# A change to a kernel

A Trainium2 kernel in raw Bass. Each change is traced through the code before it is run; then its result is given, and at the end why.

## The inputs

From the reference program:

~~~python
D_MODEL = 1024
BATCH = 1
SEQ = 256
DEPTH = 1
SB_HEADS = 8
SB_HEAD_DIM = 64
SB_WIDTH = SB_HEADS * SB_HEAD_DIM
SB_BLOCK = 128
POOL_WINDOWS = (2, 4, 8, 16)
POOL_GROUPS = 4
POOL_GROUP_DIM = 64
POOL_WIDTH = POOL_GROUPS * POOL_GROUP_DIM
GM_GROUPS = 4
GM_GROUP_DIM = 64
GM_WIDTH = GM_GROUPS * GM_GROUP_DIM
GM_CHUNK = 128
N_BRANCH = 3
D_FF = 4 * D_MODEL
RMS_EPS = 1e-6
IN_SIZES = (SB_WIDTH, SB_WIDTH, SB_WIDTH, POOL_WIDTH, GM_WIDTH, GM_WIDTH, N_BRANCH * D_MODEL)
D_IN = sum(IN_SIZES)
IN_SPLITS = tuple(int(s) for s in np.cumsum(IN_SIZES)[:-1])
DEPTH_2 = 2
N_MIXERS = 2
N_CONV_LAYERS = (DEPTH_2 + 1) // 2
N_ATTN_LAYERS = DEPTH_2 // 2
N_HEADS = 16
HEAD_DIM = D_MODEL // N_HEADS
MOBA_BLOCK = 256
MOBA_TOP_K = 3
Q_CHUNK = 64
CONV_WIDTH = 31
D_FF_2 = 4 * D_MODEL
N_MOD = 6
EPS = 1e-6
_drawn_inputs = setup_inputs
def setup_inputs(seed=0):
    out = dict(first_inputs(seed))
    for name, value in second_inputs(seed + 1).items():
        if name != "x":
            out[name + "_2"] = value
    return out
def setup_inputs(seed=0):
    import zlib
    import numpy as np
    out = dict(_drawn_inputs(seed))
    spreads = {}
    factors = {'gm_gain': 4.664,
     'b_spatial': 3.01,
     'mix_norm_g_2': 3.805,
     'conv_b_in_2': 8.0,
     'conv_dw_b_2': 8.0,
     'conv_ln_g_2': 4.692,
     'conv_ln_b_2': 8.0,
     'conv_b_out_2': 8.0,
     'attn_q_norm_g_2': 8.0,
     'attn_k_norm_g_2': 8.0}
    for name, (base, spread) in spreads.items():
        noise = np.random.default_rng([zlib.crc32(name.encode()), seed]).standard_normal(out[name].shape)
        drawn = base * np.exp(spread * noise) if base else spread * noise
        out[name] = __import__('jax').numpy.asarray(drawn.astype(out[name].dtype))
    for name, factor in factors.items():
        out[name] = (out[name] * factor).astype(out[name].dtype)
    return out
~~~

## The kernel

This version passes the check below. Parts that the changes do not touch are left out, as marked.

~~~python
from contextlib import ExitStack
import numpy as np
import concourse.bass as bass
from concourse import mybir
ALU = mybir.AluOpType
ACT = mybir.ActivationFunctionType
AX = mybir.AxisListType
F32 = mybir.dt.float32
F32R = mybir.dt.float32r
I32 = mybir.dt.int32
P = 128
SEQ = 256
TT = SEQ // P
D = 1024
KT = D // P
UNIT = 2048
RING = 4
EPS = 1e-6
RSQRT_MAGIC = 1597463007.0
HD = 64
SB_HEADS = 8
AT_HEADS = 16
TAPS = 31
PAD = TAPS - 1
SCALE = HD ** -0.5
# ... lines 26 to 33 left out
U_QKV, U_WO = 105, 117
# ... lines 35 to 71 left out
def build_kernel(nc, x, w_in, w_pool, pool_scale, gm_gain, w_spatial, b_spatial, w_br_sb, w_br_pool,
# ... lines 73 to 78 left out
    with ctx:
# ... lines 80 to 94 left out
        hi = place("hi", [P, RING, UNIT], F32R)
        lo = place("lo", [P, RING, UNIT], F32R)
        X = place("X", [P, TT, D])
        hTh = place("hTh", [P, KT, SEQ], F32R)
        hTl = place("hTl", [P, KT, SEQ], F32R)
# ... lines 100 to 104 left out
        stat = place("stat", [P, 352])
        zero_r = place("zero_r", [P, P], F32R)
        qk_gain = place("qk_gain", [P, 2])
# ... lines 108 to 159 left out
        Qs = big("Qs", 0, [P, TT, D])
        Ks = big("Ks", 8192, [P, TT, D])
        Vs = big("Vs", 16384, [P, TT, D])
        aS = hid_area("aS", 0, [P, 4, 2, 384])
        aT = big("aT", 24576, [P, 2, 2, 384])
        qT2 = ada_area("qT2", 0, [P, KT, SEQ])
        kT2 = ada_area("kT2", 8192, [P, KT, SEQ])
        ps = ctx.enter_context(nc.psum_tensor("ps", [P, 8, 512], F32))
        ident = cst[:, C_ID:C_ID + P]
# ... lines 169 to 173 left out
        dist = cst[:, C_DIST:C_DIST + 3 * P]
# ... lines 175 to 182 left out
        lo_made = sem("lo_made")
        used = sem("used")
# ... lines 185 to 224 left out
        hT_hi = sem("hT_hi")
        hT_lo = sem("hT_lo")
# ... lines 227 to 278 left out
        qk_kept = sem("qk_kept")
        qk_sq = sem("qk_sq")
        qk_ss = sem("qk_ss")
        qk_n = sem("qk_n")
        qk_tr = sem("qk_tr")
        qk_T = sem("qk_T")
        s_z = sem("s_z")
        s_arg = sem("s_arg")
        s_max = sem("s_max")
        s_exp = sem("s_exp")
        s_recip = sem("s_recip")
        s_p = sem("s_p")
        s_tr = sem("s_tr")
        s_pT = sem("s_pT")
        s_o = sem("s_o")
# ... lines 294 to 300 left out
        def split_lo(dve, n, slot, turn=False):
# ... lines 302 to 306 left out
        def act_step(act, u, j=None):
            act.wait_ge(used, u + 1)
            if not isinstance(u, int) or u + RING < N_UNITS:
                split_hi(act, u + RING, slot_of(u, j))
        def dve_step(dve, u, j=None, turn=False):
            if not isinstance(u, int) or u + RING < N_UNITS:
                split_lo(dve, u + RING, slot_of(u, j), turn)
        def slot_of(u, j):
            return (u if j is None else j) % RING
        def load(sp, n, src, j=None):
# ... lines 317 to 323 left out
        def unit_w(pe, u, j, act_h, act_l, k0, bank, first, nk=4):
            slot = slot_of(u, j)
            pe.wait_ge(lo_made, u + 1)
            wh = hi[:, slot].rearrange("p (k n) -> p k n", k=nk)
            wl = lo[:, slot].rearrange("p (k n) -> p k n", k=nk)
# ... lines 329 to 337 left out
        def unit_w_by_k(pe, units, k0, banks, fill, nk=4):
# ... lines 339 to 360 left out
        def unit_x_by_k(pe, u, k0, outs, fill):
            pe.wait_ge(lo_made, u + 1)
            wh = hi[:, slot_of(u, None)].rearrange("p (k n) -> p k n", k=4)
            wl = lo[:, slot_of(u, None)].rearrange("p (k n) -> p k n", k=4)
# ... lines 365 to 374 left out
        def mm(pe, o, lhs, rhs, start=False):
            return nc.tensor.matmul(o, lhs, rhs, start=start, stop=False, skip_group_check=True)
        def unit_x(pe, u, j, act_h, act_l, k0, outs, first, nk=4, cols=512, final=False, need=None, tail=None):
            slot = slot_of(u, j)
            pe.wait_ge(lo_made, u + 1)
            wh = hi[:, slot].rearrange("p (k n) -> p k n", k=nk)
            wl = lo[:, slot].rearrange("p (k n) -> p k n", k=nk)
            def products(o, tt, n, start, need=None):
                t = slice(tt * P, (tt + 1) * P)
                for k in range(nk):
                    if need is not None:
                        pe.wait_ge(hT_lo, need + k0 + k + 1)
                    mm(pe, o, act_h[:, k0 + k, t], wh[:, k, n], start and k == 0)
                    mm(pe, o, act_l[:, k0 + k, t], wh[:, k, n])
                    last = mm(pe, o, act_h[:, k0 + k, t], wl[:, k, n])
                return last
            if tail is not None:
                products(outs(0, 0), 0, slice(0, cols), first).then_inc(tile0_done, 1)
                products(outs(1, 0)[:, 0:SEQ], 1, slice(0, SEQ), first).then_inc(tile1_half, 1)
                products(ps[:, tail, 0:SEQ], 1, slice(SEQ, cols), True).then_inc(used, 1)
                return
            parts = UNIT // nk // cols
            for tt in range(TT):
                for c in range(parts):
                    last = products(outs(tt, c), tt, slice(c * cols, (c + 1) * cols), first,
                                    need if tt == 0 and c == 0 else None)
                if final and tt == 0:
                    last.then_inc(tile0_done, 1)
            last.then_inc(used, 1)
        def unit_by_tile(pe, u, k0):
            slot = slot_of(u, None)
            pe.wait_ge(lo_made, u + 1)
            wh = hi[:, slot].rearrange("p (k n) -> p k n", k=2)
            wl = lo[:, slot].rearrange("p (k n) -> p k n", k=2)
# ... lines 409 to 418 left out
        ROW_BANK = (3, 3, 3, 3, 3, 5)
        WARM_BANK = (2, 6, 2, 2, 5, 3)
        TAIL_BANK = (None, None, 6, 5, 3, 5)
# ... lines 422 to 435 left out
        def merged_act(act, fill, b):
            for k in range(KT):
                act.wait_ge(tr_done, 4 * fill + k // 2 + 1)
                nc.scalar.activation(hTh[:, k], tr_bank(k), ACT.Identity, bias=0.0,
                                     scale=1.0).then_inc(hT_hi, 1)
# ... lines 441 to 463 left out
        def hT_act(act, norm, bias=None):
# ... lines 465 to 467 left out
            for k in range(KT):
# ... lines 469 to 471 left out
                if bias is None:
                    ins = nc.scalar.activation(hTh[:, k], whole[:, k], ACT.Copy)
                else:
                    ins = nc.scalar.activation(hTh[:, k], whole[:, k], ACT.Identity, bias=bias(k))
# ... lines 476 to 480 left out
        def hT_dve(dve, norm, b, scale, bias=None):
            bank = ps[:, ROW_BANK[norm], 0:SEQ]
# ... lines 483 to 487 left out
            for kk in range(KT):
# ... lines 489 to 495 left out
                if bias is None:
                    ins = nc.vector.tensor_tensor(hTl[:, kk], whole[:, kk], hTh[:, kk].bitcast(F32),
                                                  ALU.subtract)
                else:
                    ins = nc.vector.scalar_tensor_tensor(out=hTl[:, kk], in0=whole[:, kk], scalar=bias(kk),
# ... lines 501 to 506 left out
        def link(dve, ins):
            links["dve"] += 1
            ins.then_inc(dve_chain, 1)
            dve.wait_ge(dve_chain, links["dve"])
# ... lines 511 to 540 left out
        def ss_col(post, c, tt=0, n=1):
            at = 4 * post + 2 * c + tt
            return stat[:, at:at + n]
        def rstd_col(post, tt=0, n=1):
            at = 8 + 2 * post + tt
            return stat[:, at:at + n]
        def first_col(post, tt, n=1):
            at = 32 + 2 * post + tt
            return stat[:, at:at + n]
        PART_SS = stat[:, 36:37]
# ... lines 551 to 574 left out
        def norm_act(act, norm, free, bias=None):
            def square_x(tt, c):
                nc.scalar.activation(junk_act[:, tt, c], halves(X, tt)[c], ACT.Square,
                                     scale=D ** -0.5, accum_out=ss_col(0, c, tt)).then_inc(ss_act, 1)
# ... lines 579 to 592 left out
            else:
# ... lines 594 to 603 left out
                nc.scalar.activation(junk_act[:, 1, 1, 0:SEQ], X[:, 1, 512:768], ACT.Square,
                                     scale=D ** -0.5, accum_out=PART_SS).then_inc(ss_act, 1)
# ... lines 606 to 614 left out
        def norm_dve(dve, norm, scale=None, between=lambda: None):
# ... lines 616 to 648 left out
        def stay_warm(n, bank=7, by=None):
            for _ in range(n):
                nc.tensor.matmul(ps[:, bank, 0:P], ident if by is None else by, ident if by is None else by,
                                 start=True, stop=True)
# ... lines 653 to 683 left out
        def y_bank(tt, c, base=0):
            return ps[:, base + 2 * tt + c]
# ... lines 686 to 695 left out
        def post_act(act, which, last):
            nc.scalar.preload_act_table_set(LN_EXP)
            for tt, c in QUARTERS:
# ... lines 699 to 701 left out
                nc.scalar.activation(junk_act[:, tt, c], y_bank(tt, c), ACT.Square,
                                     scale=D ** -0.5, accum_out=ss_col(1, c, tt)).then_inc(ss_post, 1)
# ... lines 704 to 731 left out
        def gated_dve(dve, which, last, row, scale=None, base=0, between=lambda: None):
# ... lines 733 to 759 left out
        def keep_row(act, layer, i):
            act.wait_ge(row_bc, 2 * layer + i + 1)
            nc.scalar.activation((row_a, row_b)[i][:], pair(6).rearrange("p b n -> p (b n)"),
                                 ACT.Copy).then_inc(row_kept, 1)
        def hid(t, c):
            return t[:, 4 * (c % 2):4 * (c % 2) + 4]
        def mlp_pe(pe, m):
# ... lines 767 to 774 left out
            def first(u, j, kept):
# ... lines 776 to 778 left out
            def second(par_, u, j, chunk, after=(None, None), final=False):
                pe.wait_ge(hid_lo, chunk)
                for h in range(2):
                    unit_x(pe, u + h, j + h, hid(hidh, par_), hid(hidl, par_), 0,
                           lambda tt, c, h=h: y_bank(tt, h), False, final=final and h == 1,
                           tail=TAIL_BANK[2 * m + 1] if final and h == 1 else None)
# ... lines 785 to 809 left out
        def mlp_act(act, m):
# ... lines 811 to 814 left out
            def hi_of(par_, chunk):
                act.wait_ge(sq_done, chunk + 1)
                nc.scalar.activation(hid(hidh, par_).rearrange("p k n -> p (k n)"), sqr[:],
                                     ACT.Copy).then_inc(hid_hi, 1)
            act_step(act, u0)
            act.wait_ge(used, u0 + 2)
# ... lines 821 to 823 left out
            def body(u, s, js, chunk):
                for j in js:
                    if j % 4 == 1 and j < len(js) - 1:
                        act.wait_ge(used, u + (j + 1))
# ... lines 828 to 846 left out
        ADA_MID = [(11, 0, 11), (12, 1, 6)]
# ... lines 848 to 856 left out
        def mid_load(pool, q, h):
            at = 2 * q + h
            _, layer, c = ADA_MID[q]
            pool.wait_ge(ada_step, STEPS_BEFORE_MID + 4 * at - (0 if at else 4))
            src = rows3(ada_w_2[layer])[:, 4 * h:4 * h + 4, c * 512:c * 512 + 512]
            pool.dma_start(ada_raw[:, 0], src).then_inc(mid_landed, 16)
        def ada_load(sp, chunk, h):
            number, layer, c = chunk
            sp.wait_ge(ada_step, number * 8 + (4 * h + 4))
            src = rows3(ada_w_2[layer])[:, 4 * h:4 * h + 4, bass.ds(c * 512, 512)]
            sp.dma_start(ada_raw[:, h], src).then_inc(ada_landed[h], 16)
# ... lines 868 to 881 left out
        def ada_half(dve, number, h, rows, acc):
            for k in range(4):
                step = number * 8 + (8 + 4 * h + k)
                w, s = rows[:, k], cond[:, 4 * h + k:4 * h + k + 1]
                if h == 0 and k == 0:
                    ins = nc.vector.tensor_scalar(acc[:], w, s, None, ALU.mult)
                else:
                    dve.wait_ge(ada_step, step)
                    ins = nc.vector.scalar_tensor_tensor(out=acc[:], in0=w, scalar=s, in1=acc[:],
                                                         op0=ALU.mult, op1=ALU.add)
                ins.then_inc(ada_step, 1)
# ... lines 893 to 895 left out
        def ada_keep(dve, chunk, bank=6):
# ... lines 897 to 899 left out
            nc.vector.tensor_tensor(modT[:, at], ps[:, bank, 0:4], ada_bT[:, at], ALU.add).then_inc(ada_kept, 1)
# ... lines 901 to 938 left out
        def mlp_sp(sp, m, w1, w2, ada_free):
            u0 = U_MLP[m]
            v1, v2 = rows3(w1), rows3(w2)
            def first(n, j, c, h):
# ... lines 943 to 952 left out
            for h in range(2):
                first(u0 + 2 + h, u0 + 2 + h, 1, h)
            for h in range(2):
                second(u0 + 4 + h, u0 + 4 + h, 0, h)
            with nc.sync.Fori(0, 3, 1) as i:
                n, s = 8 * i + (u0 + 6), u0 + 6
                for j in range(8):
                    c = 2 * i + (2, 1, 3, 2)[j // 2]
                    (first, second)[j // 2 % 2](n + j, s + j, c, j % 2)
# ... lines 962 to 967 left out
        qsq = big("qsq", 24576, [P, TT, 512])
        PAIRS = AT_HEADS // 2
        query_tiles = (slice(0, P), slice(P, 384))
        softmax_rows = [(i, c) for c in query_tiles for i in range(2)]
        def s_col(pair_, j, n):
            at = 320 + 16 * (pair_ % 2) + j
            return stat[:, at:at + n]
# ... lines 975 to 986 left out
        def taps_in(c):
            return taps_landed[c % 3], 16 * N_TAP_DMAS * (c // 3 + 1)
        def conv_lo(dve, k):
            dve.wait_ge(cs_y, k + 1)
            dve.wait_ge(hT_hi, 32 + k + 1)
            nc.vector.tensor_tensor(hTl[:, k], cxc[:, k], hTh[:, k].bitcast(F32),
                                    ALU.subtract).then_inc(hT_lo, 1)
        def chunk_bank(g):
# ... lines 995 to 1000 stand in the diff
            for name, src in which:
                at, n = PARAMS[name]
                if at < P:
                    v = src.rearrange("a (k p) -> (a k) p", p=P)
                    eng.dma_start(prow[at:at + n, 0], v).then_inc(landed, 16)
        def parameters_landed(eng):
            eng.wait_ge(par_in[0], 16 * 5)
            eng.wait_ge(par_in_pool, 16 * (N_PAR_DMAS[0] - 5))
        block = ctx.enter_context(nc.Block())
        @block.sync
        def _(sp):
            sp.dma_start(cst[:, 0:P], consts[:, 0:P]).then_inc(ident_in, 16)
            for tt in range(TT):
                sp.dma_start(X[:, tt], x[0, tt * P:(tt + 1) * P, :]).then_inc(x_in[tt], 16)
# ... lines 1015 to 1017 left out
            def misc_loads():
# ... lines 1019 to 1021 left out
                for g in range(4):
                    r = slice(HD * (g % 2), HD * (g % 2) + HD)
                    sp.dma_start(bsp[r, g // 2], b_spatial[0, g].partition_broadcast(HD)).then_inc(misc_in, 16)
                    sp.dma_start(wpd[r, g // 2, r], w_pool[0, g]).then_inc(misc_in, 16)
                for i, g in enumerate((attn_q_norm_g_2, attn_k_norm_g_2)):
                    for half in range(2):
                        sp.dma_start(qk_gain[HD * half:HD * half + HD, i:i + 1],
                                     g.rearrange("a d -> d a")).then_inc(qk_gain_in, 16)
            win = rows3(w_in[0])
            for c in range(4):
                for h in range(2):
# ... lines 1033 to 1043 left out
                    elif 2 * c + h >= 5:
# ... lines 1045 to 1109 left out
            for tt in range(TT):
                sp.wait_ge(x_ver, 2 * 5 + tt + 1)
                sp.dma_start(out[0, tt * P:(tt + 1) * P, :], X[:, tt]).then_inc(out_sem, 16)
            sp.wait_ge(out_sem, 32)
        @block.tensor
        def _(pe):
# ... lines 1116 to 1118 left out
            def first_parameters():
                parameters_landed(pe)
                nc.tensor.transpose(ps[:, 0, 0:N_MISC], prow[0:N_MISC, 0],
                                    ident[0:N_MISC, 0:N_MISC]).then_inc(par_tr, 1)
# ... lines 1123 to 1160 left out
            def suffix(h):
# ... lines 1162 to 1167 left out
                mm(pe, ps[:, 6, SEQ:384], tri, t[:, SEQ:384]).then_inc(sfx_done, 1)
            def values(h):
# ... lines 1170 to 1176 left out
                mm(pe, ps[r, 7, at + P:at + SEQ], vS[:, 1, v], a[:, SEQ:384]).then_inc(av_done, 1)
            for s in range(12):
                g = s // 2
                bank = chunk_bank(g)
# ... lines 1181 to 1226 left out
            def square(first, b, between):
                for c in range(2):
                    if c:
                        between()
                    for h in range(2):
# ... lines 1232 to 1234 left out
                        unit_x(pe, first + 2 * c + h, None, hTh, hTl, 4 * h,
                               lambda tt, _, c=c: y_bank(tt, c), h == 0, final=h == 1)
            def square_by_rows(first, b):
                for h in range(2):
                    for c in range(2):
                        unit_x(pe, first + 2 * h + c, None, hTh, hTl, 4 * h,
                               lambda tt, _, c=c: y_bank(tt, c), h == 0, need=8 * b if c == 0 else None,
                               tail=TAIL_BANK[2] if c == 1 and h == 1 else None)
# ... lines 1243 to 1251 left out
            def conv_in(c):
# ... lines 1253 to 1258 left out
                for h in range(2):
                    unit_w(pe, units[h], None, hTh, hTl, 0, chunk_bank(c) + h, True, nk=8)
            def conv(c):
                pe.wait_ge(*taps_in(c))
                for kk in range(2):
                    pe.wait_ge(sel_made, 2 * c + kk + 1)
                    for q in range(TAP_GROUPS):
                        for j in range(STRIPS):
                            last = mm(pe, ps[CH * j:CH * j + CH, 4 + c, kk * SEQ:(kk + 1) * SEQ],
                                      dw_sel[:, kk, q, j], taps4[:, c % 3, kk, j, 4 * q:4 * q + SEQ], q == 0)
                    last.then_inc(conv_pe, 1)
            def moments(c):
                for k in (2 * c, 2 * c + 1):
                    pe.wait_ge(cs_xc, k + 1)
                    mm(pe, ps[:, 4, 0:SEQ], ones, cacc[:, k], k == 0)
                for k in (2 * c, 2 * c + 1):
                    pe.wait_ge(cs_sq, k + 1)
                    last = mm(pe, ps[:, 4, SEQ:2 * SEQ], ones, cxc[:, k])
# ... lines 1277 to 1287 left out
            for k in range(2):
                last = mm(pe, ps[:, 4, 0:SEQ], ones, cacc[:, k], k == 0)
# ... lines 1290 to 1295 left out
            moments(1)
            pe.wait_ge(ada_kept, MID_FIRST + 2 + 1)
            conv(3)
            moments(2)
            moments(3).then_inc(cs_sum, 1)
            stay_warm(30)
            square_by_rows(U_COUT, 4)
            norm_pe(pe, 3)
# ... lines 1304 to 1387 stand in the diff
        def _(act):
            parameters_in(act, PAR_SRC[:5], par_in[0])
            nc.scalar.preload_act_table_set(LN_EXP)
            norm_act(act, 0, None)
            for n in range(2, RING):
                split_hi(act, n, n)
            act.wait_ge(par_ok, 1)
            nc.scalar.activation(cond[:, 8:16], par("c", 0, 8), ACT.Sigmoid).then_inc(cond_sig, 1)
            act_step(act, 0)
            act_step(act, 1)
            nc.scalar.activation(qT[:].rearrange("p k n -> p (k n)"),
                                 pair(0).rearrange("p b n -> p (b n)"), ACT.Copy).then_inc(qkv_kept, 1)
            for u in range(2, 8):
                act_step(act, u)
            act.wait_ge(ada_step, 8 + 8 * 2)
            nc.scalar.activation(vS[:], pair(4), ACT.Copy).then_inc(qkv_kept, 1)
            def gelu(x, dst):
                nc.scalar.activation(dst, x, ACT.Gelu_apprx_tanh).then_inc(gelu_done, 1)
            nc.scalar.preload_act_table_set(GELUS)
            act.wait_ge(pad_ok, 1)
            nc.scalar.activation(pp[:, :, 16:16 + SEQ], ps[:, 0].rearrange("p (k n) -> p k n", k=2),
                                 ACT.Copy).then_inc(p_kept, 1)
            gelu(ps[:, 1], gu[:].rearrange("p k n -> p (k n)"))
            act_step(act, 8)
            gelu(ps[:, 2], gv[:].rearrange("p t n -> p (t n)"))
            nc.scalar.preload_act_table_set("natural_log_exp_and_others")
            def softplus(h):
# ... lines 1415 to 1420 left out
                nc.scalar.activation(t, ps[:, 4 + h % 2, 0:384], ACT.Abs, scale=SCALE).then_inc(abs_done, 1)
                act.wait_ge(abs_done, h + 1)
                link_act(act, nc.scalar.activation(t, t, ACT.Exp, scale=-1.0))
                nc.scalar.activation(t, t, ACT.Ln, bias=1.0).then_inc(soft_done, 1)
            def o_split(k, bank, cols):
                nc.scalar.activation(hidh[:, k], ps[:, bank, cols], ACT.Copy).then_inc(o_hi, 1)
            for s in range(12):
                if s == 11:
                    act.wait_ge(used, U_GATE + 12)
                    nc.scalar.activation(gate[:, 5], pair(chunk_bank(5)), ACT.Copy).then_inc(gate_kept, 1)
                act_step(act, U_GATE + s)
                if s < SB_HEADS:
                    softplus(s)
                if 1 <= s < SB_HEADS + 1:
# ... lines 1435 to 1437 left out
                    nc.scalar.activation(a, a, ACT.Exp).then_inc(a_done, 1)
# ... lines 1439 to 1442 left out
                if s % 2 and s < 11:
                    g = s // 2
                    nc.scalar.activation(gate[:, g], pair(chunk_bank(g)), ACT.Copy).then_inc(gate_kept, 1)
            act.wait_ge(o_val, 1)
            for k in range(2):
                nc.scalar.activation(hidh[:, 6 + k], gt[:, 0, k * SEQ:(k + 1) * SEQ], ACT.Copy).then_inc(o_hi, 1)
            act.wait_ge(mix_done, 1)
            for k in range(2):
                nc.scalar.activation(hidh[:, 4 + k], ps[:, 5, k * SEQ:(k + 1) * SEQ], ACT.Copy,
                                     scale=par("pool_scale", k)).then_inc(o_hi, 1)
# ... lines 1453 to 1457 left out
            act.wait_ge(used, U_BR)
# ... lines 1459 to 1470 left out
            for c in range(4):
                act_step(act, U_CIN + 2 * c)
                act.wait_ge(used, U_CIN + 2 * c + 2)
                for i in range(2):
                    if c >= 2:
                        act.wait_ge(u_ok, 2 * (c - 2) + i + 1)
                    nc.scalar.activation(csg[:, c % 2, i], ps[:, chunk_bank(c) + 1, i * SEQ:(i + 1) * SEQ],
                                         ACT.Sigmoid, bias=par("conv_b_in", 8 + 2 * c + i)).then_inc(glu_sig, 1)
                act_step(act, U_CIN + 2 * c + 1)
                if c == 0:
                    keep_row(act, 0, 0)
                if c == 2:
                    act.wait_ge(conv_pe, 2)
                    for k in range(2):
                        nc.scalar.activation(cacc[:, k], ps[:, 4, k * SEQ:(k + 1) * SEQ], ACT.Identity,
                                             bias=par("conv_dw_b", k)).then_inc(conv_kept, 1)
            nc.scalar.preload_act_table_set(LN_EXP)
            act.wait_ge(first_sum, 1)
            nc.scalar.activation(cmean[:], ps[:, 4, 0:SEQ], ACT.Copy, scale=1.0 / SEQ).then_inc(first_mean, 1)
            for k in range(KT):
                act.wait_ge(cs_xc, k + 1)
                nc.scalar.activation(cxc[:, k], cacc[:, k], ACT.Square).then_inc(cs_sq, 1)
            act.wait_ge(cs_sum, 1)
            act.wait_ge(var_ok, 1)
            nc.scalar.activation(ctmp[:], ps[:, 4, 0:SEQ], ACT.Square, scale=1.0 / D).then_inc(shift_ok, 1)
            nc.scalar.activation(cshift[:], ps[:, 4, 0:SEQ], ACT.Copy, scale=1.0 / D).then_inc(shift_ok, 1)
            act.wait_ge(var_ok, 2)
            link_act(act, nc.scalar.activation(crstd[:], cvar[:], ACT.Ln))
            nc.scalar.activation(crstd[:], crstd[:], ACT.Exp, scale=-0.5).then_inc(ln_guess, 1)
            nc.scalar.preload_act_table_set(SILUS)
            for k in range(KT + 1):
                if k < KT:
                    act.wait_ge(cs_ln, k + 1)
                    nc.scalar.activation(cxc[:, k], cxc[:, k], ACT.Silu,
                                         bias=par("conv_ln_b", k)).then_inc(cs_y, 1)
                if k:
                    act.wait_ge(cs_y, k)
                    nc.scalar.activation(hTh[:, k - 1], cxc[:, k - 1], ACT.Copy).then_inc(hT_hi, 1)
            for u in range(U_COUT, U_COUT + 2):
                act_step(act, u)
            mod_norm(3, U_COUT + 4, 0, 3)
            mlp_act(act, 1)
            mod_norm(4, U_QKV, 1, 0)
            def keep_qkv(c, between=lambda: None):
# ... lines 1515 to 1559 stand in the diff
            mlp_act(act, 2)
        @block.vector
        def _(dve):
            nc.vector.sem_inc(ada_step, 8)
            nc.vector.sem_inc(ada_kept, 1)
            nc.vector.sem_inc(relu_done, 1)
            norm_dve(dve, 0)
            dve.wait_ge(par_tr, 1)
            nc.vector.tensor_copy(pcol[:, 0:N_MISC], ps[:, 0, 0:N_MISC]).then_inc(par_ok, 1)
# ... lines 1569 to 1575 left out
            for u in range(8):
                if u in (2, 3, 5, 6):
                    ada_unit(dve, *((0, 0), (0, 1), (), (1, 0), (1, 1))[u - 2])
                dve_step(dve, u)
# ... lines 1580 to 1588 left out
                if u == 3:
                    dve.wait_ge(used, 4)
                    nc.vector.tensor_copy(kT[:].rearrange("p k n -> p (k n)"),
                                          pair(2).rearrange("p b n -> p (b n)")).then_inc(kT_kept, 1)
            ada_keep(dve, ADA_IN[1])
            dve_step(dve, 8)
            def gating_norm():
                dve.wait_ge(gelu_done, 2)
                dve.wait_ge(misc_in, 16 * N_MISC_DMAS)
                for tt in range(TT):
                    link(dve, nc.vector.scalar_tensor_tensor(out=gv_sq[:], in0=gv[:, tt], scalar=1.0,
                                                             in1=gv[:, tt], op0=ALU.mult, op1=ALU.mult,
                                                             accum_out=stat[:, tt:tt + 1]))
# ... lines 1602 to 1626 left out
            for s in range(12):
                dve_step(dve, U_GATE + s)
                if 1 <= s < SB_HEADS + 1:
# ... lines 1630 to 1632 left out
                    nc.vector.tensor_tensor(t3, t3, ps[:, 6, 0:384], ALU.add).then_inc(arg_done, 1)
# ... lines 1634 to 1660 left out
            for c in range(2):
                dve.wait_ge(used, U_BR + c + 1)
# ... lines 1663 to 1666 left out
            dve.wait_ge(used, U_BR + 3)
            dve.wait_ge(gate_sig, 6)
            for c in range(2):
                g = gate[:, 2 + c]
                nc.vector.tensor_tensor(g, g, pair(4 + 2 * c), ALU.mult).then_inc(product_ok, 1)
            for c in range(2):
                for tt in range(TT):
                    dve.wait_ge(*((br_tile, 2 * c + tt + 1) if 2 * c + tt < 3 else (used, U_BR + 4)))
# ... lines 1675 to 1677 left out
                    nc.vector.tensor_tensor(gate[:, c, tt], gate[:, c, tt], g, ALU.add).then_inc(merged, 1)
# ... lines 1679 to 1745 left out
            nc.vector.tensor_scalar(cvar[:], ps[:, 4, SEQ:2 * SEQ], 1.0 / D, EPS, ALU.mult,
                                    ALU.add).then_inc(var_ok, 1)
# ... lines 1748 to 1758 left out
            link(dve, nc.vector.scalar_tensor_tensor(out=crstd[:], in0=ctmp[:], scalar=1.5, in1=crstd[:],
                                                     op0=ALU.add, op1=ALU.mult))
# ... lines 1761 to 1771 left out
            for h in range(2):
                ada_unit(dve, ADA_HEAD[1][0], h, skip(1))
                dve_step(dve, U_COUT + h, turn=h == 0)
            dve.wait_ge(pool_x, 1)
            dve.wait_ge(row_kept, 1)
            mod_scales(0, 3)
            gated_dve(dve, 2, U_COUT + 3, row_a, lambda k: mod_scale(0, 3, k),
                      between=lambda: ada_keep(dve, ADA_HEAD[1], 7))
            mod_hT(3, 5, 0, 3, U_COUT + 3)
            mlp_dve(dve, 1)
            mod_scales(1, 0)
# ... lines 1783 to 1796 stand in the diff
                    at = 32 * (c // 2)
                    cut = [slice(base + at, base + at + 32) for base in (128, 64, 256, 192)]
                    rsqrt(dve, *(stat[:, q] for q in cut), HD)
                    src = (Qs, Ks)[c // 2]
                    for cc in range(2):
                        for tt in range(TT):
                            v = src[:, tt, cc * 512:(cc + 1) * 512].rearrange("p (h d) -> p h d", d=HD)
                            m = 128 + at + 16 * cc + 8 * tt
# ... lines 1805 to 1837 stand in the diff
            dve.wait_ge(row_kept, 3)
            gated_dve(dve, 4, U_WO + 3, row_a, lambda k: mod_scale(1, 3, k), base=4)
            mod_hT(5, 8, 1, 3, U_WO + 3)
            mlp_dve(dve, 2)
            dve.wait_ge(row_kept, 4)
            gated_dve(dve, 5, U_MLP[2] + 31, row_b)
        @block.gpsimd
        def _(pool):
            nc.gpsimd.memset(zero_r[:].bitcast(F32), 0.0).then_inc(zero_ok, 1)
# ... lines 1847 to 1853 left out
            src = pp
            for g, w in enumerate(WINDOWS):
                dst, at = (pa, pb)[g % 2], w - 1
                link_pool(pool, nc.gpsimd.tensor_tensor(dst[:, :, at:], src[:, :, at:],
                                                        src[:, :, at - w // 2:16 + SEQ - w // 2], ALU.add))
                r = slice(HD * (g % 2), HD * (g % 2) + HD)
                link_pool(pool, nc.gpsimd.tensor_tensor(pool_mean[r, g // 2], dst[r, g // 2, 16:],
                                                        inv[r, g // 2], ALU.mult))
                src = dst
            nc.gpsimd.tensor_tensor(pp[:, :, 16:], pool_mean[:], pp[:, :, 16:],
                                    ALU.subtract).then_inc(pool_in, 1)
            for c in range(2):
                pool.wait_ge(product_ok, c + 1)
                nc.gpsimd.tensor_tensor(gate[:, c], gate[:, c], gate[:, 2 + c], ALU.add).then_inc(two_merged, 1)
# ... lines 1868 to 1899 left out
            for k in range(PAIRS):
                pool.wait_ge(s_recip, k + 1)
                for j, c in enumerate(query_tiles):
                    a = aS[:, k % 4, :, c]
                    y = s_col(k, 12 + 2 * j, 2).unsqueeze(2).broadcast_to([P, 2, c.stop - c.start])
                    nc.gpsimd.tensor_tensor(a, a, y, ALU.mult).then_inc(s_p, 1)
# ... lines 1906 to 1927 left out
~~~

## The check

Each version is built for the chip and then run in the instruction-level simulator with its race detector on. The run must end, and the outputs must be finite and agree with the reference within bounds. A version can fail by a data race, a semaphore race, a deadlock, NaN or inf, wrong values, a read of memory that it has not written, or a refusal by the build. The simulator fills memory that was never written with NaN and refuses most reads of bytes that still belong to an earlier tile.

## Change 1, to the kernel above

~~~diff
--- before.py
+++ after.py
@@ -995,6 +995,10 @@
             return 2 * (g % 2)
         def pair(bank):
             return ps[:, bank:bank + 2]
+        QKV_BANK = (0, 2, 0, 2, 4, 0)
+        QK_BANK = ((6, 7, 0, 1), (2, 3, 6, 7))
+        def value_bank(k):
+            return ((4, 6) if k < 4 else (0, 1))[k % 2]
         def row(v, n=D):
             return v.partition_broadcast(P)
         def parameters_in(eng, which, landed):
@@ -1304,84 +1308,110 @@
             mlp_pe(pe, 1)
             norm_pe(pe, 4)
             def qkv(c, between=lambda: None):
-                if c >= 2:
+                if 2 <= c < 4:
                     pe.wait_ge(qk_kept, c - 1)
                 for h in range(2):
                     if c == 0:
                         unit_x_by_k(pe, U_QKV + h, 4 * h, lambda tt: ps[:, tt], 6)
                         continue
                     unit_x(pe, U_QKV + 2 * c + h, None, hTh, hTl, 4 * h,
-                           lambda tt, _: ps[:, chunk_bank(c) + tt], h == 0)
+                           lambda tt, _: ps[:, QKV_BANK[c] + tt], h == 0)
                     if h == 0:
                         between()
-            def qk_transposes(src, first):
-                pe.wait_ge(qk_n, 1 + first // 4)
+            def unit_tile(u, tt, k0, o, first, need=None):
+                slot, t = slot_of(u, None), slice(tt * P, (tt + 1) * P)
+                pe.wait_ge(lo_made, u + 1)
+                wh = hi[:, slot].rearrange("p (k n) -> p k n", k=4)
+                wl = lo[:, slot].rearrange("p (k n) -> p k n", k=4)
+                for k in range(4):
+                    if need is not None:
+                        pe.wait_ge(hT_lo, need + k0 + k + 1)
+                    mm(pe, o, hTh[:, k0 + k, t], wh[:, k], first and k == 0)
+                    mm(pe, o, hTl[:, k0 + k, t], wh[:, k])
+                    last = mm(pe, o, hTh[:, k0 + k, t], wl[:, k])
+                if tt == TT - 1:
+                    last.then_inc(used, 1)
+            def qk_transposes(src, which):
+                pe.wait_ge(qk_n, which + 1)
                 for f in range(4):
-                    if first + f >= 2:
-                        pe.wait_ge(qk_T, first + f - 1)
                     for k in (2 * f, 2 * f + 1):
                         for tt in range(TT):
                             at = (k % 2) * SEQ + tt * P
-                            last = nc.tensor.transpose(ps[:, 6 + f % 2, at:at + P],
+                            last = nc.tensor.transpose(ps[:, QK_BANK[which][f], at:at + P],
                                                        src[:, tt, k * P:(k + 1) * P], ident)
                     last.then_inc(qk_tr, 1)
             def first_unit_done():
                 gate_row(pe, 1, 0)
+            def q_transposes():
+                pe.wait_ge(qk_kept, 3)
+                qk_transposes(Qs, 0)
             qkv(0)
             qkv(1, first_unit_done)
             pe.wait_ge(row_kept, 3)
             qkv(2)
             qkv(3)
-            qkv(4)
-            qk_transposes(Qs, 0)
-            qkv(5, lambda: qk_transposes(Ks, 4))
-            def out_unit(h, c):
-                unit_x(pe, U_WO + 2 * h + c, None, hTh, hTl, 4 * h,
-                       lambda tt, _: y_bank(tt, c, 4), h == 0, need=56 if c == 0 else None,
-                       tail=TAIL_BANK[4] if c == 1 and h == 1 else None)
-            for s in range(PAIRS + 4):
+            qkv(4, q_transposes)
+            pe.wait_ge(qk_kept, 4)
+            pe.wait_ge(qk_T, 2)
+            qk_transposes(Ks, 1)
+            pe.wait_ge(qk_T, 4)
+            def last_values(h, tt):
+                unit_tile(U_QKV + 10 + h, tt, 4 * h, ps[:, tt], h == 0)
+            def out_tile(c, tt):
+                unit_tile(U_WO + c, tt, 0, y_bank(tt, c, 4), True, need=56 if c == 0 and tt == 0 else None)
+            def pair_scores(s):
+                if s == 0:
+                    pe.wait_ge(qk_T, 8)
+                    pe.wait_ge(qk_kept, 5)
+                else:
+                    pe.wait_ge(s_arg, 2 * s)
+                for i in range(2):
+                    b, r = 5 + 2 * i, slice(HD * i, HD * i + HD)
+                    mm(pe, ps[:, b, 0:P], qT2[r, s, 0:P], kT2[r, s, 0:P], True)
+                    mm(pe, ps[:, b, P:384], qT2[r, s, P:SEQ], kT2[r, s, :]).then_inc(s_z, 1)
+            def pair_transposes(k):
+                pe.wait_ge(s_p, 2 * k + 2)
+                if k:
+                    pe.wait_ge(s_pT, k)
+                for i in range(2):
+                    for q in range(3):
+                        c = slice(q * P, (q + 1) * P)
+                        last = nc.tensor.transpose(ps[:, 2 + i, c], aS[:, k % 4, i, c], ident)
+                last.then_inc(s_tr, 1)
+            def pair_values(k):
+                pe.wait_ge(s_pT, k + 1)
+                if k % 4 >= 2:
+                    pe.wait_ge(hT_lo, 56 + k - 1)
+                elif k >= 4:
+                    pe.wait_ge(qk_kept, 6)
+                o = ps[:, value_bank(k)]
+                for i in range(2):
+                    r, v = slice(HD * i, HD * i + HD), slice((2 * k + i) * HD, (2 * k + i + 1) * HD)
+                    mm(pe, o[r, 0:SEQ], Vs[:, 0, v], aT[:, k % 2, i, 0:SEQ], True)
+                    last = mm(pe, o[r, P:SEQ], Vs[:, 1, v], aT[:, k % 2, i, SEQ:384])
+                last.then_inc(s_o, 1)
+            filler = {0: (0, 0), 1: (0, 1), 2: (1, 0), 4: (1, 1)}
+            for s in range(PAIRS + 3):
+                if s in filler:
+                    last_values(*filler[s])
                 if s < PAIRS:
-                    if s == 0:
-                        pe.wait_ge(qk_T, 8)
-                    if s >= 2:
-                        pe.wait_ge(s_arg, 2 * (s - 1))
-                    for i in range(2):
-                        b, r = 4 + 2 * (s % 2) + i, slice(HD * i, HD * i + HD)
-                        mm(pe, ps[:, b, 0:P], qT2[r, s, 0:P], kT2[r, s, 0:P], True)
-                        mm(pe, ps[:, b, P:384], qT2[r, s, P:SEQ], kT2[r, s, :]).then_inc(s_z, 1)
-                if s == 0:
-                    pe.wait_ge(qk_kept, 5)
-                if s < 2:
-                    stay_warm((8, 4)[s], bank=1)
-                if 3 <= s < PAIRS + 3:
-                    k = s - 3
-                    pe.wait_ge(s_p, 2 * k + 2)
-                    if k == 0:
-                        pe.wait_ge(qk_kept, 6)
-                    else:
-                        pe.wait_ge(s_pT, k)
-                    for i in range(2):
-                        for q in range(3):
-                            c = slice(q * P, (q + 1) * P)
-                            last = nc.tensor.transpose(ps[:, 2 + i, c], aS[:, k % 4, i, c], ident)
-                    last.then_inc(s_tr, 1)
-                if s >= 4:
-                    k = s - 4
-                    pe.wait_ge(s_pT, k + 1)
-                    if k >= 2:
-                        pe.wait_ge(hT_lo, 56 + k - 1)
-                    for i in range(2):
-                        r, v = slice(HD * i, HD * i + HD), slice((2 * k + i) * HD, (2 * k + i + 1) * HD)
-                        mm(pe, ps[r, k % 2, 0:SEQ], Vs[:, 0, v], aT[:, k % 2, i, 0:SEQ], True)
-                        last = mm(pe, ps[r, k % 2, P:SEQ], Vs[:, 1, v], aT[:, k % 2, i, SEQ:384])
-                    last.then_inc(s_o, 1)
-                if s == PAIRS + 1:
+                    pair_scores(s)
+                elif s == PAIRS:
+                    pe.wait_ge(hT_lo, 56 + 3)
+                    out_tile(0, 0)
+                elif s == PAIRS + 1:
+                    out_tile(0, 1)
+                else:
                     pe.wait_ge(s_arg, AT_HEADS)
-                    out_unit(0, 0)
-                if s == PAIRS + 2:
-                    out_unit(0, 1)
-            out_unit(1, 0)
-            out_unit(1, 1)
+                    out_tile(1, 0)
+                if 2 <= s < PAIRS + 2:
+                    pair_transposes(s - 2)
+                if s >= 3:
+                    pair_values(s - 3)
+            out_tile(1, 1)
+            for c in range(2):
+                unit_x(pe, U_WO + 2 + c, None, hTh, hTl, 4, lambda tt, _, c=c: y_bank(tt, c, 4), False,
+                       need=56 if c == 0 else None, tail=TAIL_BANK[4] if c == 1 else None)
             norm_pe(pe, 5)
             mlp_pe(pe, 2)
         @block.scalar
@@ -1515,45 +1545,57 @@
                 act_step(act, U_QKV + 2 * c)
                 between()
                 act_step(act, U_QKV + 2 * c + 1)
+                if c:
+                    act.wait_ge(qk_ss, c)
+                nc.scalar.activation(qsq[:], pair(QKV_BANK[c]), ACT.Square).then_inc(qk_sq, 1)
+                copy_qkv(c)
+            def copy_qkv(c):
                 dst = (Qs, Ks, Vs)[c // 2]
-                if c < 4:
-                    if c:
-                        act.wait_ge(qk_ss, c)
-                    nc.scalar.activation(qsq[:], pair(chunk_bank(c)), ACT.Square).then_inc(qk_sq, 1)
-                nc.scalar.activation(dst[:, :, (c % 2) * 512:(c % 2 + 1) * 512], pair(chunk_bank(c)),
+                nc.scalar.activation(dst[:, :, (c % 2) * 512:(c % 2 + 1) * 512], pair(QKV_BANK[c]),
                                      ACT.Copy).then_inc(qk_kept, 1)
-            def keep_T(dst, i, first):
+            def keep_T(dst, which):
                 for f in range(4):
-                    act.wait_ge(qk_tr, first + f + 1)
+                    act.wait_ge(qk_tr, 4 * which + f + 1)
                     nc.scalar.activation(dst[:, 2 * f:2 * f + 2].rearrange("p k n -> p (k n)"),
-                                         ps[:, 6 + f % 2], ACT.Copy,
-                                         scale=qk_gain[:, i:i + 1]).then_inc(qk_T, 1)
+                                         ps[:, QK_BANK[which][f]], ACT.Copy,
+                                         scale=qk_gain[:, which:which + 1]).then_inc(qk_T, 1)
+            def pair_exps(k):
+                act.wait_ge(s_max, k + 1)
+                for j, (i, c) in enumerate(softmax_rows):
+                    a = aS[:, k % 4, i, c]
+                    nc.scalar.activation(a, a, ACT.Exp, scale=SCALE, bias=s_col(k, 4 + j, 1),
+                                         accum_out=s_col(k, 8 + j, 1)).then_inc(s_exp, 1)
             keep_qkv(0)
             keep_qkv(1, lambda: keep_row(act, 1, 0))
             keep_qkv(2)
             keep_qkv(3)
             act.wait_ge(qk_gain_in, 64)
-            keep_qkv(4)
-            keep_T(qT2, 0, 0)
-            keep_qkv(5, lambda: keep_T(kT2, 1, 4))
-            for s in range(1, PAIRS + 5):
-                if s < PAIRS + 1:
-                    k = s - 1
-                    act.wait_ge(s_max, k + 1)
-                    for j, (i, c) in enumerate(softmax_rows):
-                        a = aS[:, k % 4, i, c]
-                        nc.scalar.activation(a, a, ACT.Exp, scale=SCALE, bias=s_col(k, 4 + j, 1),
-                                             accum_out=s_col(k, 8 + j, 1)).then_inc(s_exp, 1)
-                if 3 <= s < PAIRS + 3:
-                    k = s - 3
+            act_step(act, U_QKV + 8)
+            keep_T(qT2, 0)
+            act.wait_ge(used, U_QKV + 10)
+            copy_qkv(4)
+            keep_T(kT2, 1)
+            act_step(act, U_QKV + 9)
+            for s in range(PAIRS + 3):
+                if 2 <= s < PAIRS + 2:
+                    k = s - 2
                     act.wait_ge(s_tr, k + 1)
                     if k >= 2:
                         act.wait_ge(s_o, k - 1)
                     nc.scalar.activation(aT[:, k % 2], ps[:, 2:4, 0:384], ACT.Copy).then_inc(s_pT, 1)
-                if s >= 5:
-                    k = s - 5
+                if s == 4:
+                    act.wait_ge(used, U_QKV + 12)
+                    copy_qkv(5)
+                if s < PAIRS:
+                    pair_exps(s)
+                if s == 0:
+                    act_step(act, U_QKV + 10)
+                if s >= 3:
+                    k = s - 3
                     act.wait_ge(s_o, k + 1)
-                    nc.scalar.activation(hTh[:, k], ps[:, k % 2, 0:SEQ], ACT.Copy).then_inc(hT_hi, 1)
+                    nc.scalar.activation(hTh[:, k], ps[:, value_bank(k), 0:SEQ], ACT.Copy).then_inc(hT_hi, 1)
+                if s == 4:
+                    act_step(act, U_QKV + 11)
             for u in range(U_WO, U_WO + 2):
                 act_step(act, u)
             mod_norm(5, U_WO + 4, 1, 3)
@@ -1783,14 +1825,13 @@
             dve.wait_ge(row_kept, 2)
             gated_dve(dve, 3, U_MLP[1] + 31, row_b, lambda k: mod_scale(1, 0, k))
             mod_hT(4, 6, 1, 0, U_MLP[1] + 31)
-            for c in range(6):
+            for c in range(4):
                 for h in range(2):
                     dve_step(dve, U_QKV + 2 * c + h)
-                if c < 4:
-                    dve.wait_ge(qk_sq, c + 1)
-                    nc.vector.tensor_reduce(stat[:, 64 + 16 * c:80 + 16 * c].rearrange("p (t h) -> p t h", t=TT),
-                                            qsq[:].rearrange("p t (h d) -> p t h d", d=HD), AX.X,
-                                            ALU.add).then_inc(qk_ss, 1)
+                dve.wait_ge(qk_sq, c + 1)
+                nc.vector.tensor_reduce(stat[:, 64 + 16 * c:80 + 16 * c].rearrange("p (t h) -> p t h", t=TT),
+                                        qsq[:].rearrange("p t (h d) -> p t h d", d=HD), AX.X,
+                                        ALU.add).then_inc(qk_ss, 1)
                 if c in (1, 3):
                     dve.wait_ge(qk_ss, c + 1)
                     dve.wait_ge(qk_kept, c + 1)
@@ -1805,33 +1846,44 @@
                             y = stat[:, m:m + 8].unsqueeze(2).broadcast_to([P, 8, HD])
                             link(dve, nc.vector.tensor_tensor(v, v, y, ALU.mult))
                     dve_inc(qk_n)
-            for s in range(PAIRS + 5):
+            dve_step(dve, U_QKV + 8)
+            def pair_recip(k):
+                dve.wait_ge(s_exp, 4 * k + 4)
+                if k >= 2:
+                    dve.wait_ge(s_p, 2 * k - 2)
+                nc.vector.reciprocal(s_col(k, 12, 4), s_col(k, 8, 4)).then_inc(s_recip, 1)
+            def pair_arguments(s):
+                if s >= 4:
+                    dve.wait_ge(s_tr, s - 3)
+                for i in range(2):
+                    dve.wait_ge(s_z, 2 * s + i + 1)
+                    slope = float(np.float32(2.0 ** (-8.0 * (2 * s + i + 1) / AT_HEADS))) / SCALE
+                    nc.vector.scalar_tensor_tensor(out=aS[:, s % 4, i], in0=dist, scalar=slope,
+                                                   in1=ps[:, 5 + 2 * i, 0:384],
+                                                   op0=ALU.mult, op1=ALU.add).then_inc(s_arg, 1)
+                if s:
+                    pair_recip(s - 1)
+                dve.wait_ge(s_arg, 2 * s + 2)
+                for j, c in enumerate(query_tiles):
+                    link(dve, nc.vector.tensor_reduce(s_col(s, 2 * j, 2), aS[:, s % 4, :, c], AX.X, ALU.max))
+                nc.vector.tensor_scalar(s_col(s, 4, 4), s_col(s, 0, 4), -SCALE, None,
+                                        ALU.mult).then_inc(s_max, 1)
+            for s in range(PAIRS + 4):
                 if s < PAIRS:
-                    if s >= 4:
-                        dve.wait_ge(s_tr, s - 3)
-                    for i in range(2):
-                        dve.wait_ge(s_z, 2 * s + i + 1)
-                        slope = float(np.float32(2.0 ** (-8.0 * (2 * s + i + 1) / AT_HEADS))) / SCALE
-                        nc.vector.scalar_tensor_tensor(out=aS[:, s % 4, i], in0=dist, scalar=slope,
-                                                       in1=ps[:, 4 + 2 * (s % 2) + i, 0:384],
-                                                       op0=ALU.mult, op1=ALU.add).then_inc(s_arg, 1)
-                    dve.wait_ge(s_arg, 2 * s + 2)
-                    for j, c in enumerate(query_tiles):
-                        ins = nc.vector.tensor_reduce(s_col(s, 2 * j, 2), aS[:, s % 4, :, c], AX.X, ALU.max)
-                        link(dve, ins)
-                    nc.vector.tensor_scalar(s_col(s, 4, 4), s_col(s, 0, 4), -SCALE, None,
-                                            ALU.mult).then_inc(s_max, 1)
-                if 1 <= s < PAIRS + 1:
-                    k = s - 1
-                    dve.wait_ge(s_exp, 4 * k + 4)
-                    if k >= 2:
-                        dve.wait_ge(s_p, 2 * k - 2)
-                    nc.vector.reciprocal(s_col(k, 12, 4), s_col(k, 8, 4)).then_inc(s_recip, 1)
-                if s >= 5:
-                    k = s - 5
+                    pair_arguments(s)
+                elif s == PAIRS:
+                    pair_recip(s - 1)
+                if s == 1:
+                    dve_step(dve, U_QKV + 9)
+                if s >= 4:
+                    k = s - 4
                     dve.wait_ge(hT_hi, 56 + k + 1)
-                    nc.vector.tensor_tensor(hTl[:, k], ps[:, k % 2, 0:SEQ], hTh[:, k].bitcast(F32),
+                    nc.vector.tensor_tensor(hTl[:, k], ps[:, value_bank(k), 0:SEQ], hTh[:, k].bitcast(F32),
                                             ALU.subtract).then_inc(hT_lo, 1)
+                if s == 4:
+                    dve_step(dve, U_QKV + 10)
+                if s == PAIRS + 1:
+                    dve_step(dve, U_QKV + 11)
             for u in range(U_WO, U_WO + 2):
                 dve_step(dve, u, turn=u == U_WO)
             mod_scales(1, 3)
~~~

### Trace

1. The hunks, in order.
 - Names: `QKV_BANK`, `QK_BANK` and `value_bank` give PSUM banks for q/k/v products, transposes and values.
 - PE: `qkv(4)` moves to banks 4-5 and loses its `qk_kept` wait. Q transposes sit inside it. `qkv(5)` becomes four `last_values` tiles in banks 0-1. Scores use banks 5 and 7 only, values 4/6 then 0/1, and the first two output units become `out_tile`s.
 - ACT: copies split into `copy_qkv`; `keep_T`, exps and `act_step`s are re-placed.
 - DVE: QKV loop shortened to four, `pair_recip` moved ahead of the max, `dve_step`s at s=1, 4, 9.

2. Banks of chunks 0-4. `qkv(0)` and `qkv(1)` fill 0-1 and 2-3. `qkv(2)` waits `qk_kept>=1` and `qkv(3)` waits `qk_kept>=2`, so ACT's Square and Copy have left those banks. Can `qkv(4)` enter 4-5 with no wait? Scores and the tail of MLP 1 (`TAIL_BANK[3]`=5) come earlier. The tail is consumed by `gated_dve(dve, 3, ...)`, which precedes `mod_hT(4, ...)` on the DVE. `qkv(0)` consumes the hTl that `mod_hT` makes, so that read is over. `keep_row` reads pair(6), not 4-5. The `hT_lo` waits of `unit_x_by_k` are left out; its operands are exactly that data, and nothing printed in between reads 4-5.

3. Q transposes, banks 6, 7, 0, 1. 6-7 held the gate row: `pe.wait_ge(row_kept, 3)` covers it. 0-1 held chunk 2: `pe.wait_ge(qk_kept, 3)` covers it. `qk_n>=1` covers Qs. The old per-f `qk_T` wait is gone, but each f now has its own bank. K transposes, banks 2, 3, 6, 7: `qk_kept>=4` frees 2-3, and `qk_T>=2` means Q's f=0,1 in 6-7 are copied. Then `qk_T>=4` frees 0-1 for `last_values`. Each reuse has its wait.

4. Prologue cycle? ACT: `act_step(U_QKV+8)` needs used U_QKV+9, given by PE's first half of chunk 4, before `q_transposes`. `keep_T(qT2,0)` needs `qk_tr` 1..4, then used U_QKV+10 from the second half, then `copy_qkv(4)` sets `qk_kept`=5, then K's `qk_tr` 5..8. PE's K transposes need `qk_T>=2`, already given. `qk_n`=2 needs `qk_sq` 4 and `qk_kept` 4 from `keep_qkv(3)`. No cycle.

5. First scores: `qk_T>=8` frees 7, `qk_kept>=5` frees 5 and 4. Later, `s_arg>=2*s` says the DVE has read both banks of pair s-1. Two row halves (0-63 and 64-127) write different banks, 5 and 7; the Trainium skill's PSUM page says that different row tiles are not able to access the same PSUM bank at the same time.

6. Does ACT overwrite hTh while `last_values` still reads it? Fillers: s=0 and s=1 read k 0..3, s=2 and s=4 read k 4..7. ACT writes hTh[0] at s=3 after `s_o>=1`, which PE raises at s=3 behind both h=0 tiles; matmuls complete in program order per the Trainium skill's TensorE page. hTh[4] is written at ACT s=7 after `s_o>=5`, behind PE's s=4 filler. hTl follows via `hT_hi`. Closed.

7. Do the interleaved tiles keep their accumulation bits? h=0 starts bank 0 at s=0 and bank 1 at s=1; h=1 accumulates at s=2 and s=4. Other PE writes up to s=6 go to 2, 3, 4, 5, 6, 7, so no start clears banks 0-1. `used` rises at tt=1 only: U_QKV+11 at s=1 and U_QKV+12 at s=4, and `copy_qkv(5)` waits the latter.

8. Value banks.
 - k=0 bank 4, k=1 bank 6: free by step 5.
 - k=2, 3 wait `hT_lo` 57, 58: DVE has read k=0, 1, itself behind ACT's `hT_hi`.
 - k=4, 5 banks 0, 1: `qk_kept>=6`, so chunk 5 is copied, and heads 8 and up of Vs exist.
 - k=6, 7 wait `hT_lo` 61, 62: k=4, 5 read.
 Start True on [r,0:256], then accumulate on columns 128..255 over separate quadrants. Sound.

9. Transposes of aS use banks 2-3, free after `qk_T>=8`, then `s_pT>=k`. aT slot k%2 is rewritten after `s_o>=k-1`. aT overlaps qsq (24576); the last qsq read gives `qk_ss` 4, which the DVE itself waits on before the chain that leads to the first aT write.

10. Softmax columns after the reorder. At iteration s, `pair_recip(s-1)` waits `s_exp>=4*s`; ACT's exps of s-1 need `s_max>=s` from the iteration before, so nothing is circular. Columns 4-7 of slot s%2 are rewritten after exps s-2 were waited on in iteration s-1. Columns 12-15: `s_p>=2k-2` covers the pool's use of k-2. aS slot s%4: `s_tr>=s-3`.

11. Cycle test at the tight trips.
 - PE s=2: `s_p>=2` needs recip(0) in DVE s=1, which needs scores 1 (PE s=1) and exps 0 (ACT s=0).
 - ACT s=0 `act_step(U_QKV+10)` needs used U_QKV+11, which PE raises at the head of s=1.
 - PE s=5 needs `hT_lo` 57 from DVE s=4, which needs `hT_hi` 57 from ACT s=3 and scores 4.
 - PE s=7 needs `qk_kept` 6 from ACT s=4.
 - PE s=9: `s_p>=16` from recip(7) at DVE s=8, needing exps 7 at ACT s=7; `hT_lo` 61 also DVE s=8.
 - PE s=10: `hT_lo` 62 from DVE s=9, from ACT s=8, from PE s=8's `s_o` 6.
 All run forward.

12. Weight ring. DVE steps 8..11 produce U_WO..U_WO+3. Step 9 at DVE s=1 follows ACT's step 9 before its loop; step 10 at DVE s=4 follows ACT s=0; step 11 at DVE s=9 follows ACT s=4. `out_tile(0,0)` needs U_WO's lo (before the loop), `out_tile(1,0)` U_WO+1's (s=1), the last two units those of s=4 and s=9. The order of units is unchanged on each engine. The `load` lines are left out.

13. Output banks. `out_tile(0,0)` in 4: `hT_lo>=59` covers value 2. `out_tile(0,1)` in 6: the tile before waited `hT_lo>=60`, covering value 3. `out_tile(1,*)` in 5 and 7: `s_arg>=16`. Only these start; `unit_x` then adds k 4..7 with waits 61..64. Tail bank 3 was last read under `s_pT` 8, waited on by `pair_values(7)`. `used` reaches U_WO+2, +3, +4 in order, and tail increments are as before.

14. Loop ends: ACT's s=10 writes hTh[7] and DVE's s=11 writes hTl[7], giving `hT_lo` 64. New operands are ACT or DVE reads of one or two PSUM banks as fp32; at most one PSUM input per DVE instruction.

15. Forecast: a pass. The riskiest new access is ACT's early write of hTh while chunk 5 is still being multiplied; the filler order (k 0..3 done by s=1, k 4..7 by s=4) with the `s_o` wait closes it. The remaining doubt is the left-out load and norm lines.

Verdict before the run: it passes the check (chance of passing: 88 in 100).

### Result

The version passed the check. It also gave the right result on a Trainium2 chip.

## Why change 1 passed

A near version failed with a data race:

~~~text
PsumBankConflict: PSUM bank conflict (core 0): PE WRITE(ps) and the earlier DVE READ(ps) both use PSUM bank 4, partitions 0-31, and nothing orders them: the earlier instruction is DVE instruction #752 and engine PE is only synchronized with DVE instructions through #748.
Prior Instruction I-8712 : DVE TensorTensor wait:S[hT_hi]>=59 out=[dt.float32r@hTl_54_set+512:[[2048, 128], [1, 256]]] in=[dt.float32@ps_set+2048:[[4096, 128], [1, 256]], dt.float32@hTh_53_set+512:[[2048, 128], [1, 256]]] op=AluOpType.subtract  update:S[hT_lo]++1
[cut]
~~~

From that version to this one:

~~~diff
--- before.py
+++ after.py
@@ -1398,4 +1398,5 @@
                     pair_scores(s)
                 elif s == PAIRS:
+                    pe.wait_ge(hT_lo, 56 + 3)
                     out_tile(0, 0)
                 elif s == PAIRS + 1:
~~~

The tightest place is bank 4 in the trip `s == PAIRS`. `out_tile(0, 0)` starts a sum in `y_bank(0, 0, 4)`, which is bank 4, where `value_bank(2)` put pair 2's values. The DVE reads them for `hTl[:, 2]` and raises `hT_lo` to 59.

`out_tile`'s own waits do not protect that read. With `need=56` it waits for 57 before its first matmul and reaches 59 only at `k` = 2, after writes to the bank. The last earlier wait on `hT_lo` is `pair_values(3)`'s for 58, so pair 2's read is left unordered. The added `pe.wait_ge(hT_lo, 56 + 3)` orders it before the starting matmul.

The near version lacked exactly that line. Its message names the DVE subtract waiting `hT_hi>=59`, reading `ps_set+2048` (bank 4), against a PE write ordered only through #748. The PE instruction is cut from the message; it is likely the first matmul of `out_tile(0, 0)`.

Bank 6 needs no line of its own: `out_tile(0, 0)` at `k` = 3 waits for 60, which covers pair 3's read before `out_tile(0, 1)`.

The deciding rule, that two engines may not touch one PSUM bank and quadrant unordered, is stated by both the message and the Trainium skill's PSUM page.

The trace in hindsight. Step 13 decided it: "`hT_lo>=59` covers value 2" is the line the near version lacked, and its 60 for bank 6 recounts correctly. One statement there is false: "Only these start". The tail product `products(ps[:, tail, 0:SEQ], 1, slice(SEQ, cols), True)` also starts a sum, in bank 3, because `TAIL_BANK[4]` is 3.

Step 15 called the early hTh write the riskiest access; the near run shows the reuse of bank 4 breaking once its wait is missing.

Steps 2, 3 and 12 rested partly on left-out lines: the norm code, the gate row code, `load` and the splits. The pass settles those doubts for the simulator run, and the right result on the chip agrees.

To carry over. When a tile's first product is moved into a PSUM bank whose old contents another engine still reads, check that a wait covers that read before the starting matmul; operand waits placed inside the product loop can come after the first write.
